# A change to a kernel

A Trainium2 kernel in Tile. Each change is traced through the code before it is run; then its result is given, and at the end why.

## The inputs

From the reference program:

~~~python
D_MODEL = 2048
BATCH = 1
SEQ = 512
DEPTH = 1
CTX_LEN = 256
GRID_W = 64
MIX_WIDTH = D_MODEL
MLSTM_HEAD_DIM = 128
MLSTM_HEADS = (MIX_WIDTH // 2) // MLSTM_HEAD_DIM
MLSTM_WIDTH = MLSTM_HEADS * MLSTM_HEAD_DIM
MLSTM_CHUNK = 128
DIFF_V_DIM = 128
DIFF_QK_DIM = DIFF_V_DIM // 2
DIFF_HEADS = (MIX_WIDTH - MLSTM_WIDTH) // DIFF_V_DIM
DIFF_WIDTH = DIFF_HEADS * DIFF_V_DIM
ROPE_FREQS = DIFF_QK_DIM // 4
ROPE_BASE = 10000.0
Q_BLOCK = 128
D_FF = 5632
CONV_W = 3
N_MOD = 6
EPS = 1e-6
OFF_MQ = 0
OFF_MK = MLSTM_WIDTH
OFF_MV = 2 * MLSTM_WIDTH
OFF_MO = 3 * MLSTM_WIDTH
OFF_MG = 4 * MLSTM_WIDTH
OFF_DQ = OFF_MG + 4 * MLSTM_HEADS
OFF_DK = OFF_DQ + DIFF_HEADS * 2 * DIFF_QK_DIM
OFF_DV = OFF_DK + DIFF_HEADS * 2 * DIFF_QK_DIM
IN_COLS = OFF_DV + DIFF_WIDTH
kernel_name = "hybrid_mlstm_diffattn_convffn_dit_block"
~~~

The reference program's inputs, by name, type and shape:

~~~text
x: float32 [1, 512, 2048]
c: float32 [1, 2048]
ctx: float32 [1, 256, 2048]
c_ctx: float32 [2048]
w_mod: float32 [1, 2048, 12288]
b_mod: float32 [1, 12288]
g_pre_mix: float32 [1, 2048]
g_post_mix: float32 [1, 2048]
w_in: float32 [1, 2048, 7200]
b_gate: float32 [1, 4, 8]
conv_qk_w: float32 [1, 3, 2048]
conv_qk_b: float32 [1, 2048]
g_mlstm: float32 [1, 1024]
lambda_q1: float32 [1, 64]
lambda_k1: float32 [1, 64]
lambda_q2: float32 [1, 64]
lambda_k2: float32 [1, 64]
g_diff: float32 [1, 128]
w_out: float32 [1, 2048, 2048]
g_pre_ffn: float32 [1, 2048]
g_post_ffn: float32 [1, 2048]
w_up: float32 [1, 2048, 11264]
conv_ffn_w: float32 [1, 3, 11264]
conv_ffn_b: float32 [1, 11264]
w_down: float32 [1, 5632, 2048]
~~~

## The kernel

This version passes the check below. Parts that the changes do not touch are left out, as marked.

~~~python
from contextlib import ExitStack
import concourse.bass as bass
import concourse.tile as tile
from concourse import mybir
F32 = mybir.dt.float32
F32R = mybir.dt.float32r
AF = mybir.ActivationFunctionType
ALU = mybir.AluOpType
AX = mybir.AxisListType
PSUM = bass.MemoryType.PSUM
DRAM = bass.MemoryType.DRAM
P = 128
D = 2048
KT = 16
TL = 512
TC = 256
TA = TL + TC
NH = 8
DFF = 5632
NFF = DFF // P
EPS = 1e-6
LAM_INIT = 0.8 - 0.6
QS = 64 ** -0.5
KS = 128 ** -0.5
MQ, MK, MV, MO, DQ, DK, DV = 0, 8, 16, 24, 32, 40, 48
MG = 56
FIRST = [MQ, MQ + 1, MQ + 2, MQ + 3, MO, MO + 1, MO + 2, MO + 3, DQ, DQ + 1, DQ + 2, DQ + 3]
BLOCKS = [1, 1, 2, 3, 3, 3, 3]
MIXG = [[0, 1, 2, 3], [8, 9, 10, 11], [4, 5, 12, 13], [6, 7, 14, 15]]
def _cols(layout):
    off = 0
    out = {}
    for n, w in layout:
        out[n] = (off, off + w)
        off += w
    return out, off
COLS, NCOLS = _cols([
    ("c2", 32), ("bA", 32), ("gpm", 16), ("bB", 64), ("gB", 48),
    ("bg", 1), ("cqk", 64), ("gml", 8), ("gdf", 1), ("lam", 256),
])
TABS, NTABS = _cols([
# ... lines 42 to 45 left out
class Prog:
    def __init__(self, tc, I, out):
        self.tc, self.nc, self.I, self.out = tc, tc.nc, I, out
        self.pin = False
        self.ntick = 0
        self.later = []
        self.queues = ([], [])
    def mm(self, *a, **k):
        return self.pe(self.nc.tensor.matmul(*a, **k))
    def tr(self, out, in_, ident):
        return self.pe(self.nc.tensor.transpose(out, in_, ident))
    def pe(self, ins):
        if self.pin:
            self.tc.keep_in_program_order(ins)
        return ins
    def tick(self):
        if not self.pin:
            return
        self.ntick += 1
        while self.later and self.later[0][0] <= self.ntick:
            self.later.pop(0)[1]()
        q = self.queues[self.ntick % 2]
        if q and next(q[0], True):
            q.pop(0)
    def defer(self, n, fn):
        if self.pin:
            self.later.append((self.ntick + n, fn))
        else:
            fn()
    def slot(self, name, dt=F32):
        return self.p_slot.tile([P, 512], dt, tag="slot", name=name)
    def load_w(self, src, n, act=False):
# ... lines 78 to 80 left out
        for j in range(n // 512):
            if j % 2 == 0:
                w = min(1024, n - j * 512)
                raw = self.p_raw.tile([P, 1024], F32, tag="raw", name="raw")
                self.nc.sync.dma_start(raw[:, :w], src[:, j * 512:j * 512 + w])
            if act:
                hi, lo = bh[:, j, :], bl[:, j, :]
            else:
                hi = self.p_w.tile([P, 512], F32R, tag="whi", name="whi")
                lo = self.p_w.tile([P, 512], F32R, tag="wlo", name="wlo")
            self.split(hi, lo, raw[:, j % 2 * 512:(j % 2 + 1) * 512])
            his.append(hi)
            los.append(lo)
        def get(o, w):
            p, q = o // 512, o % 512
            return his[p][:, q:q + w], los[p][:, q:q + w]
        return get
    def act(self, name):
        return self.p_act.tile([P, 4, 512], F32R, tag="act", name=name)
    def split(self, hi, lo, src):
        self.nc.scalar.copy(hi, src)
        self.nc.vector.tensor_tensor(lo, src, hi.bitcast(F32), ALU.subtract)
    def mm3(self, ps, whi, wlo, ahi, alo, start, stop):
        mm = self.mm
        mm(ps, whi, ahi, start=start, stop=False)
        mm(ps, whi, alo, start=False, stop=False)
        mm(ps, wlo, ahi, start=False, stop=stop)
    def setup(self, ctx):
        nc, tc, I = self.nc, self.tc, self.I
        e = ctx.enter_context
        self.p_c = e(tc.tile_pool(name="const", bufs=1))
        self.p_slot = e(tc.tile_pool(name="slots", bufs=30))
        self.p_act = e(tc.tile_pool(name="acts", bufs=8))
        self.p_raw = e(tc.tile_pool(name="raw", bufs=3))
        self.p_w = e(tc.tile_pool(name="w", bufs=4))
        self.p_s = e(tc.tile_pool(name="small", bufs=2))
        self.ps_mm = e(tc.tile_pool(name="ps_mm", bufs=2, space=PSUM))
        self.ps_cx = e(tc.tile_pool(name="ps_cx", bufs=1, space=PSUM))
        self.ps_big = e(tc.tile_pool(name="ps_big", bufs=1, space=PSUM))
        self.ps_sm = e(tc.tile_pool(name="ps_sm", bufs=3, space=PSUM))
        self.dram = e(tc.tile_pool(name="scr", bufs=1, space=DRAM))
        self.cols = self.p_c.tile([P, NCOLS], F32, name="cols")
        self.tabs = self.p_c.tile([P, NTABS], F32, name="tabs")
        nc.sync.dma_start(self.cols, I["cols"])
        nc.sync.dma_start(self.tabs, I["tabs"])
        self.ident = self.T("ident")
        self.ones = self.T("ones")
        self.mhalf = self.p_c.tile([P, 8], F32, name="mhalf")
        nc.vector.memset(self.mhalf, -0.5)
    def C(self, n):
        a, b = COLS[n]
        return self.cols[:, a:b]
    def T(self, n):
        a, b = TABS[n]
        return self.tabs[:, a:b]
    def rstd(self, dst, ss, n, scale):
        nc = self.nc
        nc.vector.tensor_scalar(dst, ss, scale, EPS, ALU.mult, ALU.add)
        nc.gpsimd.tensor_tensor(dst, dst, self.mhalf[:, :n], ALU.pow)
    def rms_bcast(self, xs, w, name):
        nc = self.nc
        def tmp(n):
            return self.p_st.tile([P, 512], F32, tag=n, name=name + n, bufs=1 if n == "racc" else 2)
        acc = tmp("racc")
        for k in range(KT):
            if k == 0:
                nc.scalar.activation(acc[:, :w], xs[0], AF.Square)
            else:
                sq = tmp("rsq")
                nc.scalar.activation(sq[:, :w], xs[k], AF.Square)
                nc.vector.tensor_tensor(acc[:, :w], acc[:, :w], sq[:, :w], ALU.add)
        n = w // P
        pss = self.ps_sm.tile([P, 512], F32, tag="sm", name=name + "_ss")
        for j in range(n):
            self.mm(pss[:, j:j + 1], acc[:, j * P:(j + 1) * P], self.ones[:, 0:1], start=True, stop=True)
        r = self.p_s.tile([P, 4], F32, tag="r4", name=name + "_r")
        self.rstd(r[:, :n], pss[:, :n], n, 1.0 / D)
        dg = tmp("rsq")
        for j in range(n):
            nc.vector.tensor_scalar(dg[:, j * P:(j + 1) * P], self.ident, r[:, j:j + 1], None, ALU.mult)
        psb = self.ps_sm.tile([P, 512], F32, tag="sm", name=name + "_b")
        self.mm(psb[:, :w], self.ones, dg[:, :w], start=True, stop=True)
        rb = tmp("rrb")
        nc.scalar.copy(rb[:, :w], psb[:, :w])
        return rb
    def mod_a(self, kt):
        nc, I = self.nc, self.I
        ps = self.ps_big.tile([P, 1024], F32, tag="big", name="mod")
        for half in range(4):
            raw = self.p_mr.tile([P, 1024], F32, tag="mraw", name="mraw")
            nc.sync.dma_start(raw, I["wmA"][kt, :, half * 1024:(half + 1) * 1024])
            for j in range(4):
                kc = half * 4 + j
                q = kc % 4
                self.mm(ps[32 * q:32 * q + 32, :256], self.csil[:, kc, :], raw[:, j * 256:(j + 1) * 256],
                                 start=kc < 4, stop=kc >= 12, skip_group_check=True, tile_position=(0, 32 * q))
        res = self.p_st.tile([P, 256], F32, tag="mres", name="mres")
        nc.scalar.copy(res[:, :256], ps[:, :256])
        pc = self.ps_cx.tile([P, 512], F32, tag="cx", name="modc")
        self.mm(pc[:, 0:2], res[:, 0:128], self.T("sel"), start=True, stop=True)
        self.mm(pc[:, 2:4], res[:, 128:256], self.T("sel"), start=True, stop=True)
        a = self.C("bA")
        nc.vector.tensor_scalar(self.modc[:, kt, 0:2], pc[:, 0:2], a[:, 2 * kt:2 * kt + 1], None, ALU.add)
        nc.vector.tensor_scalar(self.modc[:, kt, 2:4], pc[:, 2:4], self.bA1[:, kt:kt + 1],
                                self.C("gpm")[:, kt:kt + 1], ALU.add, ALU.mult)
    def modulate_in(self, kt, which, x, rb, w, hi, lo):
        nc = self.nc
        s = self.modc[:, kt, 2 + which:3 + which]
        sh = self.modc[:, kt, which:which + 1]
        nc.vector.tensor_tensor(x, x, rb[:, :w], ALU.mult)
        nc.scalar.activation(hi, x, AF.Identity, bias=sh, scale=s)
        nc.vector.tensor_scalar(x, x, s, sh, ALU.mult, ALU.add)
        nc.vector.tensor_tensor(lo, x, hi.bitcast(F32), ALU.subtract)
    def modb_steps(self):
        nc, I = self.nc, self.I
        for q in range(4):
            for cc in range(4):
                acc = self.slot("macc")
                for kg in range(4):
                    for j in range(4):
                        if j % 2 == 0:
                            raw = self.p_raw.tile([P, 1024], F32, tag="raw", name="raw")
                            nc.sync.dma_start(raw, I["wmB"][q, cc, kg, :, j * 512:(j + 2) * 512])
                        kc = kg * 4 + j
                        c = self.c1[:, kc:kc + 1]
                        r = raw[:, j % 2 * 512:(j % 2 + 1) * 512]
                        if kc == 0:
                            nc.vector.tensor_scalar(acc, r, c, None, ALU.mult)
                        else:
                            nc.vector.scalar_tensor_tensor(acc, r, c, acc, ALU.mult, ALU.add)
                    if kg < 3:
                        yield
                self.defer(12, lambda q=q, cc=cc, acc=acc: self.modb_cols(q, cc, acc))
                yield
    def modb_cols(self, q, cc, acc):
        nc = self.nc
        pc = self.ps_sm.tile([P, 512], F32, tag="sm", name="modr")
        for j in range(4):
            self.mm(pc[:, j:j + 1], acc[:, j * P:(j + 1) * P], self.ones[:, 0:1], start=True, stop=True)
        ks = slice(q * 16 + cc * 4, q * 16 + cc * 4 + 4)
        r = self.mcol[:, ks]
        nc.vector.tensor_tensor(r, pc[:, :4], self.C("bB")[:, ks], ALU.add)
        if q != 1:
            gs = slice((0, 0, 1, 2)[q] * 16 + cc * 4, (0, 0, 1, 2)[q] * 16 + cc * 4 + 4)
            nc.vector.scalar_tensor_tensor(r, r, 1.0 if q == 2 else 0.0, self.C("gB")[:, gs], ALU.add, ALU.mult)
        if q in (0, 3) and cc == 3:
            self.defer(6, lambda: self.modb_row(q))
    def modb_row(self, q):
        pc = self.ps_sm.tile([P, 512], F32, tag="sm", name="modr")
        self.tr(pc[:16, :P], self.mcol[:, q * 16:q * 16 + 16], self.ident)
        t = self.p_s.tile([16, P], F32, tag="mrow", name="mrow", bufs=1)
        self.nc.vector.tensor_copy(t, pc[:16, :P])
        self.nc.gpsimd.dma_start(self.gg_d[q // 3].rearrange("(a b) -> a b", b=P), t)
    def phase_in(self):
        nc, I = self.nc, self.I
        pc = self.p_c
        self.modc = pc.tile([P, KT, 4], F32, name="modc_sb")
        self.bA1 = pc.tile([P, KT], F32, name="bA1")
        self.c1 = pc.tile([P, KT], F32, name="c1")
        self.nlam = pc.tile([P, 1], F32, name="nlam")
        self.gg_d = self.dram.tile([2, D], F32, name="gg_d")
        self.mcol = pc.tile([P, 64], F32, name="mcol")
        lam = self.C("lam").rearrange("p (a b) -> p a b", b=64)
        lt = self.slot("lt")[:, :128].rearrange("p (a b) -> p a b", b=64)
        l2 = self.p_s.tile([P, 2], F32, tag="l2", name="l2")
        nc.vector.tensor_tensor(lt, lam[:, 0::2, :], lam[:, 1::2, :], ALU.mult)
        nc.vector.reduce_sum(l2, lt, axis=AX.X)
        nc.scalar.activation(l2, l2, AF.Exp)
        nc.vector.tensor_tensor(self.nlam, l2[:, 1:2], l2[:, 0:1], ALU.subtract)
        nc.vector.tensor_scalar(self.nlam, self.nlam, -LAM_INIT, None, ALU.add)
        self.steps = self.modb_steps()
        self.nstep = 0
        self.mix = [None] * KT
        self.mix_d = self.dram.tile([KT, P, TL], F32, name="mix_d")
        self.acc_d = self.dram.tile([48, P, TL], F32, name="acc_d")
        self.acc = {}
        with self.tc.tile_pool(name="start", bufs=2) as self.p_st, \
                self.tc.tile_pool(name="mraw", bufs=4) as self.p_mr:
            self.startup()
            self.spill([b + h for h in (1, 2, 3) for b in (MQ, MO, DQ)])
            self.context()
            for base in (MQ, MO, DQ):
                self.lat_tile(base + 4)
            self.spill([b + 4 for b in (MQ, MO, DQ)])
        with self.tc.tile_pool(name="at1", bufs=1) as self.p_at1, \
                self.tc.tile_pool(name="cst", bufs=2) as self.p_cst, \
                self.tc.tile_pool(name="a3", bufs=14) as self.p_a3:
            self.attn_setup()
            self.pin = True
            self.gates_in(*self.proj(MG, True))
            self.queues[0].append(self.gates())
            for h in range(NH):
                if h >= 5:
                    for base in (MQ, MO, DQ):
                        self.lat_tile(base + h)
                elif h >= 1:
                    for base in (MQ, MO, DQ):
                        t = self.slot("accr")
                        nc.sync.dma_start(t, self.acc_d[base + h])
                        self.acc[base + h] = t
                hd = Head()
                if 0 < h < 5:
                    self.step(48)
                self.diff_q(hd, h)
                self.diff_k(hd, h, *self.proj(DK + h, True))
                self.diff_v(hd, h, *self.proj(DV + h, True))
                self.queues[1].append(self.diff_rest(hd, h))
                self.mlstm_qo(hd, h)
                self.mlstm_k(hd, h, *self.proj(MK + h, True))
                self.mlstm_v(hd, h, *self.proj(MV + h, True))
                self.queues[0].append(self.mlstm_rest(hd, h))
            self.phase_out_1()
            while self.queues[0] or self.queues[1] or self.later:
                self.tick()
            self.pin = False
    def step(self, limit):
        if self.nstep < limit:
            self.nstep += 1
            next(self.steps, None)
    def lat_tile(self, m):
        ps, _ = self.proj(m, False)
        self.acc[m] = self.slot("acc")
        self.nc.scalar.copy(self.acc[m], ps)
    def spill(self, ms):
        for m in ms:
            self.nc.gpsimd.dma_start(self.acc_d[m], self.acc.pop(m))
    def startup(self):
        nc, I = self.nc, self.I
        self.csil = self.p_st.tile([P, KT, 32], F32, name="csil", bufs=1)
        c2 = self.C("c2").rearrange("p (k j) -> p k j", j=2)
        th = self.p_st.tile([P, KT, 2], F32, name="cth", bufs=1)
# ... lines 312 to 318 left out
        for k in range(KT):
            t = self.slot("xT")
            nc.sync.dma_start(t, I["xT"][k])
            xs.append(t)
        rb = self.rms_bcast(xs, TL, "rx")
        self.ah = [self.act("lhi") for _ in range(4)]
        self.al = [self.act("llo") for _ in range(4)]
        def prep(kt):
            self.mod_a(kt)
            hi, lo = self.hl(kt)
            self.modulate_in(kt, 0, xs[kt], rb, TL, hi, lo)
        prep(0)
        n = kt0 = woff = 0
        for b, nk in enumerate(BLOCKS):
            if b == 5:
                self.context_stats()
            for part in range(3):
# ... lines 336 to 341 left out
                for j in range(4):
                    m = FIRST[part * 4 + j]
                    n += 1
                    if n % 5 < 2:
                        ps = self.ps_mm.tile([P, 512], F32, tag="mm", name="mm0")
                    else:
                        ps = self.ps_sm.tile([P, 512], F32, tag="sm", name="mm0")
                    for k2 in range(nk):
                        self.mm3(ps, *get((j * nk + k2) * P, P), *self.hl(kt0 + k2), k2 == 0, k2 == nk - 1)
                    if b == 0:
                        self.acc[m] = self.slot("acc")
                        nc.scalar.copy(self.acc[m], ps)
                    else:
                        nc.vector.tensor_tensor(self.acc[m], ps, self.acc[m], ALU.add)
            kt0 += nk
    def context_stats(self):
        nc, I = self.nc, self.I
        self.cxs = []
        for k in range(0, KT, 2):
            t = self.p_st.tile([P, 512], F32, tag="cT", name="cT", bufs=8)
            nc.sync.dma_start(t.rearrange("p (k t) -> p k t", k=2), I["cT"][k // 2])
            self.cxs += [t[:, :TC], t[:, TC:]]
        self.rbc = self.rms_bcast(self.cxs, TC, "rc")
    def context(self):
        self.chl = []
        for kt in range(KT):
            t = self.slot("chl", F32R)
            self.modulate_in(kt, 1, self.cxs[kt], self.rbc, TC, t[:, :TC], t[:, TC:])
            self.chl.append(t)
    def hl(self, kt):
        return self.ah[kt // 4][:, kt % 4, :], self.al[kt // 4][:, kt % 4, :]
    def proj(self, m, with_ctx):
        get = self.load_w(self.I["w1"][m], 2048)
        psl = self.ps_mm.tile([P, 512], F32, tag="mm", name="mm")
        psc = None
        if with_ctx:
            psc = self.ps_cx.tile([P, 512], F32, tag="cx", name="cx")[:, :TC]
# ... lines 379 to 390 left out
    def attn_setup(self):
        nc = self.nc
        pa = self.p_at1
        self.cos = self.slot("cos")
        self.sin = self.slot("sin")
        nc.gpsimd.dma_start(self.cos, self.I["rope"][0])
        nc.gpsimd.dma_start(self.sin, self.I["rope"][1])
        self.cw = pa.tile([P, 16, 4], F32, name="cw")
# ... lines 399 to 401 left out
        self.gml = pa.tile([P, 8], F32, name="gml")
        nc.vector.tensor_scalar(self.gml, self.C("gml"), 0.5, None, ALU.mult)
        self.gdf = pa.tile([P, 1], F32, name="gdf")
        nc.vector.tensor_scalar(self.gdf, self.C("gdf"), 1.0 - LAM_INIT, None, ALU.mult)
    def gates_in(self, psl, psc):
        nc = self.nc
        bg = self.C("bg")
        self.gl, self.gc = self.slot("g_lat"), self.slot("g_ctx")[:, :TC]
        nc.scalar.activation(self.gl, psl, AF.Identity, bias=bg)
        nc.scalar.activation(self.gc, psc, AF.Identity, bias=bg)
    def gates(self):
        nc = self.nc
        R = 40
        pg = self.p_s
        gl, gc = self.gl, self.gc
        if True:
            def g(name):
                return self.p_a3.tile([R, TA], F32, tag="a3", name=name)
# ... lines 420 to 429 left out
            nc.scalar.activation(L_, L_, AF.Ln, bias=1.0)
            nc.vector.scalar_tensor_tensor(F_, F_, 0.0, L_, ALU.min, ALU.subtract)
            nc.vector.memset(L_, 1.0)
            nc.vector.memset(L_[0:8, 0:TA:P], 0.0)
# ... lines 434 to 437 left out
            nc.vector.tensor_tensor_scan(b_[32:40, ::-1], L_[32:40, ::-1], F_[32:40, ::-1], 0.0, ALU.mult, ALU.add)
            nc.vector.tensor_tensor(I_, I_, b_, ALU.subtract)
            nc.vector.memset(L_, 0.0)
            nc.vector.tensor_copy(L_[0:8, P:TA:P], b_[0:8, P - 1:TA - 1:P])
# ... lines 442 to 444 left out
            mp = pg.tile([R, 6], F32, name="g_mp")
            ml = pg.tile([R, 6], F32, name="g_ml")
            dl = pg.tile([R, 6], F32, name="g_dl")
# ... lines 448 to 452 left out
            nc.vector.tensor_copy(ml[32:40, :], M_[32:40, 0:TA:P])
            nc.vector.tensor_tensor(dl, mp, ml, ALU.subtract)
            def v3(t):
                return t.rearrange("r (c t) -> r c t", t=P)
            def bc(t):
                return t.unsqueeze(2).broadcast_to([R, 6, P])
            W_ = F_
            S_ = L_
            nc.vector.tensor_tensor(v3(W_), bc(mp), v3(M_), ALU.subtract)
            nc.scalar.activation(W_, W_, AF.Exp)
            nc.vector.tensor_tensor(v3(S_), v3(I_), bc(ml), ALU.subtract)
            nc.vector.tensor_scalar(S_[0:8, 0:P], S_[0:8, 0:P], dl[0:8, 1:2], None, ALU.add)
            nc.vector.tensor_scalar(S_[32:40, TA - P:TA], S_[32:40, TA - P:TA], dl[32:40, 4:5], None, ALU.add)
# ... lines 466 to 469 left out
            self.row_d = self.dram.tile([2, 2, NH, TL], F32, name="row_d")
            self.dec_d = self.dram.tile([2, NH, 6], F32, name="dec_d")
# ... lines 472 to 476 left out
            self.dec = self.p_at1.tile([P, 2, NH, 6], F32, name="dec")
            nc.gpsimd.dma_start(self.dec.rearrange("p a b c -> p (a b c)"),
                                self.dec_d.rearrange("a b c -> (a b c)").unsqueeze(0).broadcast_to([P, 96]))
            for _ in range(9):
                yield
            pa = self.p_at1
            self.acol = pa.tile([P, 6, 2, 8], F32, name="acol")
            self.wscol = pa.tile([P, 6, 2, 8], F32, name="wscol")
            self.flcol = pa.tile([P, 6, 2, 8], F32, name="flcol")
            for src, dst in ((I_, self.acol), (S_, self.wscol), (b_, self.flcol)):
                ps = self.ps_sm.tile([P, 512], F32, tag="sm", name="gt")
# ... lines 488 to 490 left out
                for d in range(2):
                    nc.scalar.copy(dst[:, :, d, :], pv[:, :, 32 * d:32 * d + 8])
                yield
    def conv3(self, dst, src, w, n):
        nc = self.nc
        nc.scalar.activation(dst, src, AF.Identity, bias=w[:, 3:4], scale=w[:, 1:2])
        nc.vector.scalar_tensor_tensor(dst[:, 1:n], src[:, 0:n - 1], w[:, 0:1], dst[:, 1:n], ALU.mult, ALU.add)
        nc.vector.scalar_tensor_tensor(dst[:, 0:n - 1], src[:, 1:n], w[:, 2:3], dst[:, 0:n - 1], ALU.mult, ALU.add)
    def mlstm_qo(self, hd, h):
        nc = self.nc
        q = self.slot("q")
        self.conv3(q, self.acc.pop(MQ + h), self.cw[:, h, :], TL)
        th = self.slot("qth")
        nc.scalar.activation(th, q, AF.Tanh)
        nc.vector.scalar_tensor_tensor(q, th, 1.0, q, ALU.add, ALU.mult)
        hd.q = q
        to = self.acc.pop(MO + h)
        nc.scalar.activation(to, to, AF.Tanh, scale=0.5)
        nc.vector.tensor_scalar(to, to, 1.0, self.gml[:, h:h + 1], ALU.add, ALU.mult)
        hd.to = to
    def mlstm_k(self, hd, h, psl, psc):
        nc = self.nc
        k = self.p_a3.tile([P, 774], F32, tag="a3", name="k")
        th = self.p_a3.tile([P, 774], F32, tag="a3", name="kth")
        w = self.cw[:, 8 + h, :]
        self.conv3(k[:, 0:TC], psc, w, TC)
        self.conv3(k[:, TC:TA], psl, w, TL)
        nc.scalar.activation(th[:, :TA], k[:, :TA], AF.Tanh, scale=1.0 / KS)
        nc.vector.scalar_tensor_tensor(k[:, :TA], th[:, :TA], 1.0, k[:, :TA], ALU.add, ALU.mult)
        hd.k = k
    def tr6(self, src, name):
        out = []
        for a, n in ((0, 4), (4, 2)):
            ps = self.ps_sm.tile([P, 512], F32, tag="sm", name=name)
            for j in range(n):
                self.tr(ps[:, j * P:(j + 1) * P], src[:, (a + j) * P:(a + j + 1) * P], self.ident)
            out.append((a, n, ps[:, :n * P].rearrange("p (c d) -> p c d", d=P)))
        return out
    def v_in(self, psl, psc):
        vt = self.p_a3.tile([P, 774], F32, tag="a3", name="vt")
        self.nc.scalar.copy(vt[:, 0:TC], psc)
        self.nc.scalar.copy(vt[:, TC:TA], psl)
        return vt
    def v_nat(self, vt, w):
        v = self.p_a3.tile([P, 6, 129], F32, tag="a3", name="v")
        for a, n, pv in self.tr6(vt, "vtp"):
            self.nc.scalar.copy(v[:, a:a + n, 0:P], pv)
        if w > P:
            self.nc.vector.memset(v[:, :, P:P + 1], 1.0)
        return v
    def mlstm_v(self, hd, h, psl, psc):
        hd.v = self.v_in(psl, psc)
    def mlstm_rest(self, hd, h):
# ... lines 544 to 546 left out
        for d in range(2):
            for i, lst in ((0, mrow), (1, wrow)):
                t = self.slot("row")
                nc.sync.dma_start(t, self.row_d[i, d, h:h + 1, :].broadcast_to([P, TL]))
                lst.append(t)
        yield
        yield
        for d in range(2):
            w = mrow[d]
            m = self.T("mf") if d == 0 else self.T("mb")
            for j in range(4):
                col = 2 + j if d == 0 else j
                nc.vector.scalar_tensor_tensor(w[:, j * P:(j + 1) * P], w[:, j * P:(j + 1) * P],
                                               self.acol[:, col, d, h:h + 1], m, ALU.subtract, ALU.max)
            nc.scalar.activation(w, w, AF.Exp, scale=-1.0)
            nc.gpsimd.tensor_tensor(wrow[d], q, wrow[d], ALU.mult)
        parts = self.tr6(k, "kt")
        kw = []
        for d in range(2):
            t = self.p_a3.tile([P, 774], F32, tag="a3", name="kw")
            kw.append(t[:, :TA].rearrange("p (c d) -> p c d", d=P))
        for a0, n, pv in parts:
            for d, a, b, s in ((0, 0, 5, 0), (1, 0, 2, 4), (1, 3, 6, 1)):
                lo, hi = max(a, a0), min(b, a0 + n)
                if lo < hi:
                    nc.vector.tensor_tensor(kw[d][:, lo:hi, :], pv[:, lo - a0:hi - a0, :],
                                            self.wscol[:, s + lo - a:s + hi - a, d, h:h + 1].broadcast_to([P, hi - lo, P]),
                                            ALU.mult)
        yield
        v = self.v_nat(hd.v, 129)
        yield
        pss = self.ps_sm.tile([P, 512], F32, tag="sm", name="s")
        for j in range(4):
            self.mm(pss[:, j * P:(j + 1) * P], k[:, TC + j * P:TC + (j + 1) * P], q[:, j * P:(j + 1) * P],
                    start=True, stop=True)
        for d in range(2):
            nc.vector.tensor_tensor(mrow[d], pss, mrow[d], ALU.mult)
        yield
        C = [self.p_cst.tile([P, 4, 129], F32, tag="cst", name="cst") for _ in range(2)]
        ps = self.ps_sm.tile([P, 512], F32, tag="sm", name="st")
        for d in range(2):
            o = ps[:, d * 129:(d + 1) * 129]
            self.mm(o, kw[d][:, 0, :], v[:, 0, :], start=True, stop=False)
            self.mm(o, kw[d][:, 1, :], v[:, 1, :], start=False, stop=True)
        for d in range(2):
            nc.scalar.copy(C[d][:, 0, :], ps[:, d * 129:(d + 1) * 129])
        yield
        for d in range(2):
            blks = (2, 3, 4) if d == 0 else (5, 4, 3)
            ps = self.ps_sm.tile([P, 512], F32, tag="sm", name="st")
            for i, blk in enumerate(blks):
                self.mm(ps[:, i * 129:(i + 1) * 129], kw[d][:, blk, :], v[:, blk, :], start=True, stop=True)
            for i, blk in enumerate(blks):
                col = blk if d == 0 else blk - 2
                nc.vector.scalar_tensor_tensor(C[d][:, i + 1, :], C[d][:, i, :], self.dec[:, d, h, col:col + 1],
                                               ps[:, i * 129:(i + 1) * 129], ALU.mult, ALU.add)
            yield
        hn = self.slot("hn")
        ss = self.p_s.tile([P, 4], F32, tag="hss", name="hss")
        for j in range(4):
            po = self.ps_sm.tile([P, 512], F32, tag="sm", name="o")
            js = slice(j * P, (j + 1) * P)
            for d in range(2):
                o = po[:, d * 129:(d + 1) * 129]
                st = j if d == 0 else 3 - j
                self.mm(o, mrow[d][:, js], v[:, 2 + j, :], start=True, stop=False)
                self.mm(o, wrow[d][:, js], C[d][:, st, :], start=False, stop=True)
            den = self.p_s.tile([P, 2], F32, tag="den", name="den")
            fl = self.p_s.tile([P, 2], F32, tag="fl", name="fl")
            nc.vector.tensor_copy(fl[:, 0:1], self.flcol[:, 2 + j, 0, h:h + 1])
            nc.vector.tensor_copy(fl[:, 1:2], self.flcol[:, j, 1, h:h + 1])
            pd = po[:, :258].rearrange("p (a b) -> p a b", b=129)[:, :, 128]
            nc.vector.scalar_tensor_tensor(den, pd, -1.0, fl, ALU.mult, ALU.max)
            nc.vector.tensor_tensor(den, pd, den, ALU.max)
            nc.vector.reciprocal(den, den)
            nc.scalar.activation(hn[:, js], po[:, 0:P], AF.Copy, scale=den[:, 0:1])
            nc.vector.scalar_tensor_tensor(hn[:, js], po[:, 129:257], den[:, 1:2], hn[:, js], ALU.mult, ALU.add)
            nc.scalar.activation(self.junk(), hn[:, js], AF.Square, accum_out=ss[:, j:j + 1])
            yield
        self.rstd(ss, ss, 4, 1.0 / P)
        h3 = hn.rearrange("p (a b) -> p a b", b=P)
        nc.vector.tensor_tensor(h3, h3, ss.unsqueeze(2).broadcast_to([P, 4, P]), ALU.mult)
        yield
        yield
        pt = self.ps_sm.tile([P, 512], F32, tag="sm", name="ht")
        for j in range(4):
            self.tr(pt[:, j * P:(j + 1) * P], hn[:, j * P:(j + 1) * P], self.ident)
        nc.vector.tensor_tensor(hd.to, pt, hd.to, ALU.mult)
        self.put_mix(h, hd.to)
        yield
    def rope(self, dst, src):
        nc = self.nc
        t = self.slot("rot")
        nc.vector.stream_shuffle(t, src, [i ^ 16 for i in range(32)])
        nc.vector.tensor_tensor(t, t, self.sin, ALU.mult)
        nc.vector.tensor_tensor(dst, src, self.cos, ALU.mult)
        nc.vector.tensor_tensor(dst, dst, t, ALU.add)
    def diff_q(self, hd, h):
        nc = self.nc
        q = self.acc.pop(DQ + h)
        self.rope(q, q)
        hd.qa = [self.slot("qa", F32R) for _ in range(2)]
        hd.ql = self.slot("ql", F32R)
        for c in range(2):
            cs = slice(64 * c, 64 * c + 64)
            os = slice(64 - 64 * c, 128 - 64 * c)
            nc.scalar.copy(hd.qa[c][cs, :], q[cs, :])
            nc.scalar.copy(hd.qa[c][os, :], q[cs, :])
            nc.vector.tensor_tensor(hd.ql[cs, :], q[cs, :], hd.qa[c][cs, :].bitcast(F32), ALU.subtract)
    def diff_k(self, hd, h, psl, psc):
        nc = self.nc
        k = self.p_a3.tile([P, 774], F32, tag="a3", name="dk")
        nc.scalar.copy(k[:, 0:TC], psc)
        nc.scalar.copy(k[:, TC:TA], psl)
        self.rope(k[:, TC:TA], k[:, TC:TA])
        hd.kb = [self.p_a3.tile([P, 774], F32R, tag="a3", name="kb") for _ in range(2)]
        for c in range(2):
            cs = slice(64 * c, 64 * c + 64)
            os = slice(64 - 64 * c, 128 - 64 * c)
            nc.scalar.copy(hd.kb[c][cs, :TA], k[cs, :TA])
            nc.vector.tensor_tensor(hd.kb[c][os, :TA], k[cs, :TA], hd.kb[c][cs, :TA].bitcast(F32), ALU.subtract)
    def diff_v(self, hd, h, psl, psc):
        hd.dv = self.v_in(psl, psc)
    def diff_rest(self, hd, h):
        nc = self.nc
        on = self.slot("on")
        ss = self.p_s.tile([P, 4], F32, tag="oss", name="oss")
        st = {}
        def score(t, c):
            if c == 0:
                st[t] = ([], self.p_s.tile([P, 2], F32, tag="z", name="z", bufs=3),
                         self.p_s.tile([P, 2], F32, tag="mx", name="mx", bufs=3))
            pr, z, mx = st[t]
            cs = slice(64 * c, 64 * c + 64)
            ts = slice(t * P, (t + 1) * P)
            ps = self.ps_big.tile([P, 1024], F32, tag="big", name="sc")
            for ks in (slice(0, 512), slice(512, TA)):
                self.mm(ps[:, ks], hd.qa[c][:, ts], hd.kb[c][:, ks], start=True, stop=False)
                self.mm(ps[:, ks], hd.ql[cs, ts], hd.kb[c][cs, ks], start=False, stop=True)
            nc.vector.reduce_max(mx[:, c:c + 1], ps[:, :TA], axis=AX.X)
            nc.vector.tensor_scalar(mx[:, c:c + 1], mx[:, c:c + 1], -QS, None, ALU.mult)
            p = self.p_a3.tile([P, 774], F32, tag="a3", name="p")
            nc.scalar.activation(p[:, :TA], ps[:, :TA], AF.Exp, bias=mx[:, c:c + 1], scale=QS, accum_out=z[:, c:c + 1])
            pr.append(p)
            if c == 1:
                rz = self.p_s.tile([P, 2], F32, tag="rz", name="rz", bufs=3)
                cf = self.p_s.tile([P, 1], F32, tag="cf", name="cf")
                nc.vector.reciprocal(rz, z)
                nc.vector.scalar_tensor_tensor(cf, rz[:, 1:2], z[:, 0:1], self.nlam, ALU.mult, ALU.mult)
                nc.vector.scalar_tensor_tensor(pr[0][:, :TA], pr[1][:, :TA], cf, pr[0][:, :TA], ALU.mult, ALU.add)
                st[t] = (pr[0], rz)
        def ptr(t):
            p, rz = st[t]
            pT = self.p_a3.tile([P, 774], F32, tag="a3", name="pT")
            for a, n, pv in self.tr6(p, "pt"):
                nc.scalar.copy(pT[:, a * P:(a + n) * P].rearrange("p (c d) -> p c d", d=P), pv)
            st[t] = (pT, rz)
        def pv(t):
            pT, rz = st.pop(t)
            ts = slice(t * P, (t + 1) * P)
            po = self.ps_sm.tile([P, 512], F32, tag="sm", name="do")
            for j in range(6):
                self.mm(po[:, :P], pT[:, j * P:(j + 1) * P], v[:, j, 0:P], start=j == 0, stop=j == 5)
            nc.scalar.activation(on[:, ts], po[:, :P], AF.Copy, scale=rz[:, 0:1])
            nc.scalar.activation(self.junk(), on[:, ts], AF.Square, accum_out=ss[:, t:t + 1])
        score(0, 0)
        yield
        v = self.v_nat(hd.dv, P)
        yield
        score(0, 1)
        yield
        for t in range(1, 4):
            score(t, 0)
            yield
            ptr(t - 1)
            yield
            score(t, 1)
            yield
            pv(t - 1)
            yield
        ptr(3)
        yield
        pv(3)
        self.rstd(ss, ss, 4, 1.0 / P)
        o3 = on.rearrange("p (a b) -> p a b", b=P)
        nc.vector.tensor_tensor(o3, o3, ss.unsqueeze(2).broadcast_to([P, 4, P]), ALU.mult)
        yield
        yield
        pt = self.ps_sm.tile([P, 512], F32, tag="sm", name="ot")
        for j in range(4):
            self.tr(pt[:, j * P:(j + 1) * P], on[:, j * P:(j + 1) * P], self.ident)
        m = self.slot("mixd")
        nc.scalar.activation(m, pt, AF.Copy, scale=self.gdf)
        self.put_mix(8 + h, m)
        yield
    def put_mix(self, k, t):
        if k % 8 < 6:
            self.nc.gpsimd.dma_start(self.mix_d[k], t)
        else:
            self.mix[k] = t
    def junk(self):
        return self.p_s.tile([P, P], F32, tag="junk", name="junk", bufs=1)
    def get_mix(self, k):
        if self.mix[k] is None:
            self.mix[k] = self.slot("mixr")
            self.nc.sync.dma_start(self.mix[k], self.mix_d[k])
        return self.mix[k]
    def nat_unit(self, get, acts, tt, y, cc, first, pool, tag):
        nc = self.nc
        ts = slice(tt * P, (tt + 1) * P)
        ps = pool.tile([P, 512], F32, tag=tag, name="nat")
        for j in range(4):
            self.mm3b(ps, acts[0][j][:, ts], acts[1][j][:, ts], *get(j * 512, 512), j == 0, j == 3)
            if j % 2 == 1:
                self.tick()
        if first:
            y[tt][cc] = self.slot("y")
            nc.scalar.copy(y[tt][cc], ps)
        else:
            nc.vector.tensor_tensor(y[tt][cc], ps, y[tt][cc], ALU.add)
    def nat_group(self, wsrc, acts, y, first, pool, tag):
        for cc in range(4):
            get = self.load_w(wsrc(cc), 2048)
            for tt in range(4):
                self.nat_unit(get, acts, tt, y, cc, first, pool, tag)
    def nat_last(self, wsrc, acts, y, pool, tag, n_act, each, post):
        gets = [self.load_w(wsrc(cc), 2048, act=cc < n_act) for cc in range(4)]
        for tt in range(4):
            for cc in range(4):
                self.nat_unit(gets[cc], acts, tt, y, cc, False, pool, tag)
                each(tt, cc)
            post(tt)
    def mm3b(self, ps, ahi, alo, whi, wlo, start, stop):
        mm = self.mm
        mm(ps, ahi, whi, start=start, stop=False)
        mm(ps, ahi, wlo, start=False, stop=False)
        mm(ps, alo, whi, start=False, stop=stop)
    def stat(self, ss, cc, t):
        self.nc.scalar.activation(self.junk5(), t, AF.Square, accum_out=ss[:, cc:cc + 1])
    def junk5(self):
        return self.p_x.tile([P, 512], F32, tag="junk5", name="junk5", bufs=2)
    def stat_done(self, ss):
        r = self.p_s.tile([P, 1], F32, tag="rs1", name="rs1")
        self.nc.vector.reduce_sum(r, ss, axis=AX.X)
        self.rstd(r, r, 1, 1.0 / D)
        return r
    def load_row(self, g):
        out = []
        for cc in range(4):
            t = self.p_x.tile([P, 512], F32, tag="row", name="row", bufs=4)
            self.nc.sync.dma_start(t, self.gg_d[g:g + 1, cc * 512:(cc + 1) * 512].broadcast_to([P, 512]))
            out.append(t)
        return out
    def new_ss(self):
        return self.p_s.tile([P, 4], F32, tag="ss4", name="ss4", bufs=4)
    def mix_acts(self, g):
        hi, lo = self.act("mhi"), self.act("mlo")
        for j, k in enumerate(MIXG[g]):
            self.split(hi[:, j, :], lo[:, j, :], self.get_mix(k))
        return [hi[:, j, :] for j in range(4)], [lo[:, j, :] for j in range(4)]
    def phase_out_1(self):
        self.y = [[None] * 4 for _ in range(4)]
        nxt = self.mix_acts(0)
        for g in range(3):
            cur = nxt
            if g < 2:
                nxt = self.mix_acts(g + 1)
            self.nat_group(lambda cc: self.I["wo"][cc, g], cur, self.y, g == 0, self.ps_mm, "mm")
    def phase_out(self):
        nc, I = self.nc, self.I
        y = self.y
        self.x1_d = self.dram.tile([4, P, D], F32, name="x1_d")
# ... lines 819 to 821 left out
        def each(tt, cc):
            self.stat(ssy[tt], cc, y[tt][cc])
            nc.vector.tensor_tensor(y[tt][cc], y[tt][cc], rows[cc], ALU.mult)
        def post(tt):
            r = self.stat_done(ssy[tt])
            ss = self.p_s.tile([P, 4], F32, tag="ssx", name="ssx")
            xs = []
            for cc in range(4):
                xn = self.p_x.tile([P, 512], F32, tag="xn", name="xn", bufs=8)
                cs = slice(cc * 512, (cc + 1) * 512)
                nc.sync.dma_start(xn, I["xn"][tt, :, cs])
                nc.vector.scalar_tensor_tensor(xn, y[tt][cc], r, xn, ALU.mult, ALU.add)
                self.stat(ss, cc, xn)
                nc.gpsimd.dma_start(self.x1_d[tt, :, cs], xn)
                xs.append(xn)
            r2 = self.stat_done(ss)
# ... lines 838 to 842 left out
        rows += self.load_row(0)
        self.nat_last(lambda cc: I["wo"][cc, 3], acts, y, self.ps_mm, "mm", 3, each, post)
        self.ah = [self.act("hhi") for _ in range(4)]
        self.al = [self.act("hlo") for _ in range(4)]
        for tt in range(4):
            if tt == 2:
                self.early = self.up_mm(0, 0, 256)
            ts = slice(tt * P, (tt + 1) * P)
            for cc in range(4):
                if cc:
                    pt = self.ps_sm.tile([P, 512], F32, tag="sm", name="xt")
                else:
                    pt = self.ps_big.tile([P, 1024], F32, tag="big", name="xt")[:, :512]
                for j in range(4):
                    self.tr(pt[:, j * P:(j + 1) * P], y[tt][cc][:, j * P:(j + 1) * P], self.ident)
                hf = self.p_x.tile([P, 512], F32, tag="hf", name="hf", bufs=4)
                for j in range(4):
                    k = cc * 4 + j
                    js = slice(j * P, (j + 1) * P)
                    sh, sc = self.mcol[:, 16 + k:17 + k], self.mcol[:, 32 + k:33 + k]
                    nc.scalar.activation(hf[:, js], pt[:, js], AF.Identity, bias=sh, scale=sc)
                h3 = hf.rearrange("p (a b) -> p a b", b=P)
                hi, lo = self.ah[cc][:, :, ts], self.al[cc][:, :, ts]
                nc.vector.tensor_copy(hi, h3)
                nc.vector.tensor_tensor(lo, h3, hi.bitcast(F32), ALU.subtract)
    def up_mm(self, m, t0, t1, part=None):
        if part is None:
            part = (self.load_w(self.I["wu"][m], 2048), self.ps_mm.tile([P, 512], F32, tag="mm", name="mm"))
        get, ps = part
        for kt in range(KT):
            hi, lo = self.hl(kt)
            self.mm3(ps[:, t0:t1], *get(kt * P, P), hi[:, t0:t1], lo[:, t0:t1], kt == 0, kt == KT - 1)
        return part
    def up(self, m):
        ps = (self.up_mm(m, 256, TL, self.early) if m == 0 else self.up_mm(m, 0, TL))[1]
        u = self.p_x.tile([P, 512], F32, tag="u", name="u", bufs=4)
        c = self.cff.rearrange("p (a b) -> p a b", b=4)
        self.conv3(u, ps, c[:, m, :], TL)
        if m >= 12:
            self.step(64)
        return u
    def phase_ffn(self):
        nc, I = self.nc, self.I
# ... lines 886 to 888 left out
        def each(tt, cc):
            self.stat(ssy[tt], cc, y[tt][cc])
            nc.vector.tensor_tensor(y[tt][cc], y[tt][cc], rows[cc], ALU.mult)
        def post(tt):
            r = self.stat_done(ssy[tt])
            for cc in range(4):
                x1 = self.slot("x1")
                cs = slice(cc * 512, (cc + 1) * 512)
                nc.sync.dma_start(x1, self.x1_d[tt, :, cs])
                nc.vector.scalar_tensor_tensor(x1, y[tt][cc], r, x1, ALU.mult, ALU.add)
                nc.sync.dma_start(self.out[tt, :, cs], x1)
        NG = NFF // 4
        for g in range(NG):
            acts = ([], [])
            for j in range(4):
# ... lines 904 to 907 left out
                nc.vector.tensor_tensor(u, u, v, ALU.mult)
                hi = self.slot("fhi", F32R)
                lo = self.slot("flo", F32R)
                self.split(hi, lo, u)
                acts[0].append(hi)
# ... lines 913 to 918 left out
    def build(self):
        with ExitStack() as ctx:
            self.setup(ctx)
            self.phase_in()
            self.p_x = ctx.enter_context(self.tc.tile_pool(name="ext", bufs=2))
            self.cff = self.p_x.tile([P, 88 * 4], F32, name="cff", bufs=1)
            self.nc.sync.dma_start(self.cff, self.I["cff"])
            self.phase_out()
            self.phase_ffn()
def kernel(**inputs):
# ... lines 929 to 932 left out
    A = {k: np.asarray(v) for k, v in inputs.items()}
    con = np.ascontiguousarray
    def colt(v):
        return v.reshape(-1, P).T
# ... lines 937 to 966 left out
    bm = A["b_mod"][0].reshape(6, D)
    cols = np.zeros((P, NCOLS), f32)
    def put(n, v):
        a, b = COLS[n]
        cols[:, a:b] = v.reshape(P, b - a)
    put("c2", np.stack([colt(A["c"][0]), colt(A["c_ctx"])], axis=2))
    put("bA", np.stack([colt(bm[0]), colt(bm[1])], axis=2))
# ... lines 974 to 985 left out
    arrays["cff"] = con(cf.reshape(4, 2, NFF, P).transpose(3, 2, 1, 0)).reshape(P, 88 * 4)
    lam = np.concatenate([A["lambda_q1"][0], A["lambda_k1"][0], A["lambda_q2"][0], A["lambda_k2"][0]])
    put("lam", np.broadcast_to(lam, (P, 256)))
    arrays["cols"] = cols
    tabs = np.zeros((P, NTABS), f32)
    i = np.arange(P)
# ... lines 992 to 1005 left out
    rope = np.stack([np.tile(np.cos(ang).T, (2, 1)), np.tile((np.sin(ang) * sgn).T, (2, 1))])
    arrays["rope"] = con(rope.astype(f32))
    nc = bacc.Bacc("TRN2", target_bir_lowering=False, num_devices=1)
    I = {}
    arrays = {f"in_{k}": v for k, v in arrays.items()}
    for k, v in arrays.items():
        I[k[3:]] = nc.dram_tensor(k, v.shape, mybir.dt.from_np(v.dtype), kind="ExternalInput").ap()
    out = nc.dram_tensor("out_0_dram", (4, P, D), F32, kind="ExternalOutput").ap()
# ... lines 1014 to 1018 left out
~~~

## The check

Each version is built for the chip and then run in the instruction-level simulator with its race detector on. The run must end, and the outputs must be finite and agree with the reference within bounds. A version can fail by a data race, a semaphore race, a deadlock, NaN or inf, wrong values, a read of memory that it has not written, or a refusal by the build. The simulator fills memory that was never written with NaN and refuses most reads of bytes that still belong to an earlier tile. Tile gives a tile its slot at its first write; tiles of one tag take their slots in the order in which the code first writes them, while other ready work may be reordered; a deadlock over slots is found when the kernel is built.

## Change 1, to the kernel above

~~~diff
--- before.py
+++ after.py
@@ -646,13 +646,14 @@
         q = self.acc.pop(DQ + h)
         self.rope(q, q)
         hd.qa = [self.slot("qa", F32R) for _ in range(2)]
-        hd.ql = self.slot("ql", F32R)
+        hd.ql = [self.slot("ql", F32R) for _ in range(2)]
         for c in range(2):
             cs = slice(64 * c, 64 * c + 64)
             os = slice(64 - 64 * c, 128 - 64 * c)
             nc.scalar.copy(hd.qa[c][cs, :], q[cs, :])
             nc.scalar.copy(hd.qa[c][os, :], q[cs, :])
-            nc.vector.tensor_tensor(hd.ql[cs, :], q[cs, :], hd.qa[c][cs, :].bitcast(F32), ALU.subtract)
+            for to in (cs, os):
+                nc.vector.tensor_tensor(hd.ql[c][to, :], q[cs, :], hd.qa[c][cs, :].bitcast(F32), ALU.subtract)
     def diff_k(self, hd, h, psl, psc):
         nc = self.nc
         k = self.p_a3.tile([P, 774], F32, tag="a3", name="dk")
@@ -677,12 +678,11 @@
                 st[t] = ([], self.p_s.tile([P, 2], F32, tag="z", name="z", bufs=3),
                          self.p_s.tile([P, 2], F32, tag="mx", name="mx", bufs=3))
             pr, z, mx = st[t]
-            cs = slice(64 * c, 64 * c + 64)
             ts = slice(t * P, (t + 1) * P)
             ps = self.ps_big.tile([P, 1024], F32, tag="big", name="sc")
             for ks in (slice(0, 512), slice(512, TA)):
                 self.mm(ps[:, ks], hd.qa[c][:, ts], hd.kb[c][:, ks], start=True, stop=False)
-                self.mm(ps[:, ks], hd.ql[cs, ts], hd.kb[c][cs, ks], start=False, stop=True)
+                self.mm(ps[:, ks], hd.ql[c][:, ts], hd.kb[c][:, ks], start=False, stop=True)
             nc.vector.reduce_max(mx[:, c:c + 1], ps[:, :TA], axis=AX.X)
             nc.vector.tensor_scalar(mx[:, c:c + 1], mx[:, c:c + 1], -QS, None, ALU.mult)
             p = self.p_a3.tile([P, 774], F32, tag="a3", name="p")
~~~

### Trace

1. Hunk 1 (`diff_q`): `hd.ql` becomes two [P,512] F32R tiles of tag "slot" (pool `slots`, `bufs=30`), each written by two 64-partition VectorE subtractions. Hunk 2 (`score`): `cs` is removed; the second matmul takes all 128 partitions of `hd.ql[c]` and `hd.kb[c]`, into the same "big" PSUM columns.

2. Values. `qa[c]` holds hi(q_c) in both halves; `kb[c]` holds hi(k_c) at `cs` and lo(k_c) at `os`. The first matmul gives qhi·khi + qhi·klo. The second used to give qlo·khi and now gives qlo·khi + qlo·klo. The extra term belongs to the exact product, so the score moves towards it.

3. First reads. For c=0 the loop `for to in (cs, os)` writes partitions 0-63 and 64-127; for c=1, 64-127 and 0-63. All of `ql[c]` is written before `score`. Is `kb[c]` written fully up to column 768? `diff_k` writes `[cs, :TA]` and `[os, :TA]`; the reads stop at TA. No unwritten byte.

4. Operands. Both inputs of the subtraction start at the same partition (0 or 64), so the VectorE quadrant hazard in the Trainium skill's "VectorE: DVE Perf Modes" is absent; only the output crosses halves, the form `kb[c][os]` has. Matmul: K=128, M=128, N=512 or 256, one bank each, same start/stop flags. `cs` has no remaining use in `score`. Local `to` clashes with nothing in `diff_q`.

5. Space. The tag keeps 30 slots of 2 KiB, so SBUF does not grow. The question is whether 30 slots still carry one more live tile per head.

6. Count at the start of head 1. `chl` takes 16, held until the last context projection. `cos`, `sin`: 18. `mlstm_rest(0)` still needs `q` and `to`: 20. `accr` for MQ+1, MO+1, DQ+1: 23. `self.step(48)` keeps a `macc`: 24. `on` of head 0 depends on queue progress.

7. Queue progress. The tick lines of `proj` are left out; the 16 `kt` trips suggest about 16 ticks per projection, so 8 advances per queue. After MK and MV of head 0, `diff_rest(0)` has had about 16 of 19 advances: `score(3, 1)` is the 14th, so `qa`/`ql` of head 0 are releasable, while `on` waits for the final transposes. With `on`: 25.

8. `diff_q(1)`: `rot` comes and goes; `qa` 2 and `ql` 2 give 29, then q (DQ+1) goes: 28. Formerly 27. The first tick pair of the DK projection starts `mlstm_rest(0)`, which asks for four `row` tiles: 32 wanted, formerly 31.

9. What can free slots before those rows are needed? `on` goes after about three advances, at its transposes, with no new slot first. The old count falls to 30, which exactly fits. The new count falls to 31: the last row, `wrow[1]`, has no slot. `mixd`, later in the tag, queues behind it.

10. Other holders. `q` of head 0 is read by `nc.gpsimd.tensor_tensor(wrow[d], q, wrow[d], ALU.mult)`, which needs `wrow[1]`. `to` goes only at the end of `mlstm_rest(0)`. MQ+1 and MO+1 go in `mlstm_qo(1)`, whose own `q` slot comes later in the tag. `qa`/`ql` of head 1 go after `score(3, 1)` of head 1, later in pinned PE order. `mrow` goes after the `o` matmuls, which stand with `wrow[1]`'s in that order.

11. Could `macc` rescue it? It frees after its fourth step and 12 ticks. The `step` calls inside `proj` are not printed; at one per projection, head 1 opens at about the sixth step, so the group ends at the eighth, in DV. The `wrow` matmul comes at about the ninth advance, near tick 18, close to or before the deferred `modb_cols`. Heads 2 and 4 open at other phases (about 11 and 21), head 3 at a group's end, so a head with no timely release is likely.

12. The cycle that would result: `wrow[1]` waits for a slot; the free candidates wait for pinned matmuls; the `o` matmul, ahead of them, waits for `wrow[1]`. Race concerns: Tile orders the new reads and writes through the tiles themselves.

13. Weighing. Arithmetic, initialisation and operand legality hold. The slot budget, by the printed lines, appears to have been exactly 30 at the tightest point, and one more long-lived tile per head breaks it. The hidden tick and step rates leave some doubt. The forecast is a slot deadlock found at build.

Verdict before the run: it deadlocks (chance of passing: 27 in 100).

### Result

The version deadlocked.

~~~text
DeadlockException: Deadlock detected!
Tile fl_3637 (needed by I-3638, InstTensorCopy from kernel.py::616) is waiting for a slot of tag 'fl' (without tag= or offset=, a tile's tag is its name) of pool 'small' (bufs=2); all of that tag's slots are held by fl_3575, fl_3603.
Tile row_3257 (needed by I-3258, InstDMACopy from kernel.py::550) is waiting for a slot of tag 'slot' of pool 'slots' (bufs=30); all of that tag's slots are held by acc_338, accr_3174, accr_3176, chl_1901, chl_1906, chl_1911, chl_1916, chl_1921, chl_1926, chl_1931, chl_1936, chl_1941, chl_1946, chl_1951, chl_1956, chl_1961, chl_1966, chl_1971, chl_1976, cos_2233, macc_3180, q_2759, qa_3194, qa_3195, ql_3196, ql_3197, row_3251, row_3253, row_3255, sin_2234.
Tile whi_3713 (needed by I-3715, InstTensorCopy from kernel.py::101) is waiting for a slot of tag 'whi' (without tag= or offset=, a tile's tag is its name) of pool 'w' (bufs=4); all of that tag's slots are held by whi_3487, whi_3491, whi_3703, whi_3707.
Tile raw_4114 (needed by I-4115, InstDMACopy from kernel.py::203) is waiting for a slot of tag 'raw' (without tag= or offset=, a tile's tag is its name) of pool 'raw' (bufs=3); all of that tag's slots are held by raw_3711, raw_3921, raw_3931.
If the tiles on a line above must be live at the same time, raise bufs= for their tag or give some of them another tag.
  line 1014, in kernel: with tile.TileContext(nc) as tc:
~~~

## Trying a fix

Step 9 found it: `row_3257` is `wrow[1]`, the fourth row; `row_3251`, `row_3253`, `row_3255` hold slots among the 30, as do `ql_3196` and `ql_3197`. `accr_3174` and `accr_3176` (MQ+1, MO+1) sit idle until `mlstm_qo(1)`, so their loads can move there.

~~~diff
--- before.py
+++ after.py
@@ -275,8 +275,7 @@
                         self.lat_tile(base + h)
                 elif h >= 1:
-                    for base in (MQ, MO, DQ):
-                        t = self.slot("accr")
-                        nc.sync.dma_start(t, self.acc_d[base + h])
-                        self.acc[base + h] = t
+                    t = self.slot("accr")
+                    nc.sync.dma_start(t, self.acc_d[DQ + h])
+                    self.acc[DQ + h] = t
                 hd = Head()
                 if 0 < h < 5:
@@ -286,4 +285,9 @@
                 self.diff_v(hd, h, *self.proj(DV + h, True))
                 self.queues[1].append(self.diff_rest(hd, h))
+                if 0 < h < 5:
+                    for base in (MQ, MO):
+                        t = self.slot("accr")
+                        nc.sync.dma_start(t, self.acc_d[base + h])
+                        self.acc[base + h] = t
                 self.mlstm_qo(hd, h)
                 self.mlstm_k(hd, h, *self.proj(MK + h, True))
~~~

During DK and DV of heads 1 to 4, two idle `accr` tiles leave and one extra `ql` stays: 29 wanted with all rows, 30 with `on`. At `mlstm_qo` the rows are likely gone, giving about 29 even with the previous `to` and `hn`. Heads 5 to 7 likely drain `mlstm_rest` during their `lat_tile` projections. A second `macc` or the unprinted tick rate could still exceed 30; SBUF totals stay unchanged. Chance of passing: 83 in 100.

The patched version passed the check.

The run confirms that the build now orders every instruction and that the check passes; the patched version was not run on a chip. The patch cures the fault and keeps both `ql` tiles. It gives up the early loads of MQ and MO in heads 1 to 4, which no longer precede the DK and DV projections in the code. The forecast's `mlstm_qo` count and the draining in heads 5 to 7 rest on left-out tick lines; the pass does not prove them one by one.

## Why change 1 failed

Tile gives a slot at the first write, in code order within a tag, so every tile of the tag that is written and whose last use has not yet run counts against the 30 of `slot`, whether that use waits for a pinned matmul or, as with MQ+1, for a later slot. With one `ql` tile the tightest moment needed 26 slots plus four rows, exactly 30. That protected the earlier kernel, and `hd.ql = [self.slot("ql", F32R) for _ in range(2)]` spent the last slot.

On a chip. The build stops while the instructions are being ordered, so no program exists and nothing reaches a chip.

The trace in hindsight. The forecast was right. Steps 8 and 9 decided it: 31 wanted against 30 once `on` is gone.
Step 10 is false in "MQ+1 and MO+1 go in `mlstm_qo(1)`": MQ+1 does, but MO+1 is changed in place and kept by `hd.to = to`, so its slot stays. The patched version gains from loading it later, not from an earlier release.
Step 11 is false in "head 1 opens at about the sixth step": `macc_3180` is numbered between `accr_3176` and `qa_3194`, so `self.step(48)` opened a group there, the first of its four steps. That step rested on left-out `proj` lines, as did the tick rate in step 7. The result settles that `macc` gives no rescue, already in head 1.

To carry over. When a change adds a long-lived tile to a shared tag, add up the live tiles at the tightest overlap of the work in flight against `bufs`, then check whether any holder can be released without the waiting tile: its last use must not read that tile, need a later slot of the tag, or stand behind that tile's consumers in an order that is kept. Look also for tiles that are loaded well before their first use.
